# Transformer block: three attention branches, gated merge, layer norms and MLP

A Trainium2 kernel in Tile, and a series of changes to it. Each change is traced through the code, then its result is given.

Weights and inputs arrive by DMA, are split into a rounded high part and a remainder, and TensorE multiplies the parts into fp32 PSUM banks. The main loop walks `items`: each item takes a bank, runs its matmuls, and is evacuated at the start of the next item into `slot` tiles, of which there are `NSLOT`, 42. Between the projections and within them `step` advances the generators `sb_head`, `dil_head` and `da_block`, which it admits by bank weight against `BANKS` and by a minimum `gap` of steps. Tile supplies the semaphores; slots and banks of a tag are given out in the order of first writes in the code, so a tile for which every possible release stands behind it never gets its slot.

## The inputs

The reference program's inputs, by name, type and shape:

~~~text
x: float32 [1, 512, 1024]
p: float32 [1, 1, 512, 256]
w_in: float32 [1, 1024, 10752]
da_lambda: float32 [1, 4, 64]
da_norm: float32 [1, 128]
w_branch_da: float32 [1, 512, 1024]
w_branch_sb: float32 [1, 512, 1024]
w_branch_dil: float32 [1, 512, 1024]
w_out: float32 [1, 1024, 1024]
ln1_g: float32 [1, 1024]
ln1_b: float32 [1, 1024]
w_up: float32 [1, 1024, 4096]
w_down: float32 [1, 4096, 1024]
w_ple_gate: float32 [1, 1024, 1024]
w_ple: float32 [1, 256, 1024]
ln2_g: float32 [1, 1024]
ln2_b: float32 [1, 1024]
rel_bias: float32 [32, 16]
~~~

## The kernel

This version passes the check below. Parts that the changes do not touch are left out, as marked.

~~~python
import math
from collections import deque
from contextlib import ExitStack
import numpy as np
import concourse.bass as bass
from concourse import mybir
from concourse.masks import make_identity
F32 = mybir.dt.float32
F32R = mybir.dt.float32r
BF16 = mybir.dt.bfloat16
AF = mybir.ActivationFunctionType
OP = mybir.AluOpType
S = 512
D = 1024
P = 128
FF = 4096
ALPHA = 2.0 ** 0.25
EPS = 1e-5
LAM_INIT = 0.8 - 0.6 * math.exp(0.0)
NEG = -1.0e30
REL_BUCKETS = 32
REL_MAX_DIST = 2048
OFF = {}
_o = 0
for _n, _s in (("da_q", 512), ("da_k", 512), ("da_v", 512), ("sb_q", 512), ("sb_k", 512),
               ("sb_v", 512), ("dl_q", 1536), ("dl_k", 1536), ("dl_v", 1536), ("gate", 3072)):
    OFF[_n] = _o
    _o += _s
def main_order():
    o = [("T", "sb_q", 0), ("T", "sb_k", 0), ("T", "sb_q", 1), ("T", "sb_k", 1), ("V", "sb_v", 0)]
    for j in (2, 3):
        o += [("T", "sb_q", j), ("T", "sb_k", j)]
    for h in range(4):
        for g in range(3):
            o += [("T", "dl_q", 4 * g + h), ("T", "dl_k", 4 * g + h)]
            if h == 1:
                o += [("V", "dl_v", g)]
    for h in range(4):
        o += [("T", "da_q", h), ("T", "da_k", h)]
        if h == 1:
            o += [("V", "da_v", 0)]
    for j in range(8):
        for i in range(3):
            o += [("T", "gate", 8 * i + j)]
    return o
def trunk(tc, a, out):
    nc = tc.nc
    es = ExitStack()
    with es:
        big = es.enter_context(tc.tile_pool(name="big", bufs=64))
        ring = es.enter_context(tc.tile_pool(name="ring", bufs=1))
        one = es.enter_context(tc.tile_pool(name="one", bufs=1))
        psum = es.enter_context(tc.tile_pool(name="psum", bufs=1, space=bass.MemoryType.PSUM))
        dram = es.enter_context(tc.tile_pool(name="dram", bufs=1, space=bass.MemoryType.DRAM))
        nc.scalar.preload_act_table_set("natural_log_exp_and_others")
        NSLOT = 42
        uid = [0]
        def nm(s):
            uid[0] += 1
            return f"{s}_{uid[0]}"
        def slot(name, dt=F32):
            return big.tile([P, 512], dt, name=nm(name), tag="s", bufs=NSLOT)
        def small(name, n):
            return one.tile([P, n], F32, name=nm(name), tag=f"sm{n}", bufs=12 if n < 8 else 8)
        def mm_bank():
            return psum.tile([P, 512], F32, name=nm("mm"), tag="mm", bufs=2)
        def at_bank():
            return psum.tile([P, 512], F32, name=nm("at"), tag="at", bufs=6)
        def mm3(ps, wh, wl, xh, xl, start, stop):
            nc.tensor.matmul(ps, wh, xh, start=start, stop=False, skip_group_check=True)
            nc.tensor.matmul(ps, wh, xl, start=False, stop=False, skip_group_check=True)
            nc.tensor.matmul(ps, wl, xh, start=False, stop=stop, skip_group_check=True)
        flip = [0]
        def cp(o, i):
            flip[0] ^= 1
            if flip[0]:
                nc.scalar.copy(o, i)
            else:
                nc.vector.tensor_copy(o, i)
        def split_psum(ps, name, scale=1.0):
            h = slot(name + "h", F32R)
            lo = slot(name + "l", F32R)
            nc.scalar.activation(h, ps, AF.Copy, scale=scale)
            nc.vector.scalar_tensor_tensor(lo, ps, scale, h.bitcast(F32), op0=OP.mult, op1=OP.subtract)
            return h, lo
        def sub_hi(o, ps, sc, hi):
            nc.vector.scalar_tensor_tensor(o, ps, sc, hi.bitcast(F32), op0=OP.mult, op1=OP.subtract)
        A, B = slice(0, 64), slice(64, 128)
        def evac_stacked(ps, name, sc):
            ta, tb = slot(name + "a", F32R), slot(name + "b", F32R)
            nc.scalar.activation(ta[A], ps[A], AF.Copy, scale=sc)
            nc.scalar.activation(tb[B], ps[B], AF.Copy, scale=sc)
            sub_hi(ta[B], ps[A], sc, ta[A])
            sub_hi(tb[A], ps[B], sc, tb[B])
            return ta, tb
        def evac_twice(ps, name, sc):
# ... lines 97 to 101 left out
            sub_hi(lb[B], ps[B], sc, tb[B])
            nc.scalar.copy(ta[B], ta[A].bitcast(F32))
            nc.vector.tensor_copy(la[B], la[A].bitcast(F32))
            nc.scalar.copy(tb[A], tb[B].bitcast(F32))
            nc.vector.tensor_copy(lb[A], lb[B].bitcast(F32))
            return (ta, la), (tb, lb)
        def mm_pair(ps, st, tw, side, cs, cm, start, stop):
            hi, lo = tw[side]
            nc.tensor.matmul(ps, st[side][:, cs], hi[:, cm], start=start, stop=False, skip_group_check=True)
            nc.tensor.matmul(ps, st[side][:, cs], lo[:, cm], start=False, stop=stop, skip_group_check=True)
        RING, RAW, NSUM = 7, 4, 3
        ORDERED, AHEAD = 17, 4
        loads, sums, chunks, placed = [], [], [], []
        st = {"dma": 0, "sum": 0, "split": 0}
        def load(src, w, own=False):
            s = {"src": src, "w": w, "uses": 0, "own": own}
            loads.append(s)
            return s
        def total(s1, s2):
            s = {"of": (s1, s2), "w": s1["w"], "uses": 0}
            s1["uses"] += 1
            s2["uses"] += 1
            sums.append(s)
            return s
        def chunk_of(s):
            c = {"from": s, "w": s["w"]}
            s["uses"] += 1
            chunks.append(c)
            return c
        def chunk(src, w):
            return chunk_of(load(src, w))
        def fill():
            while st["dma"] < len(loads):
                s = loads[st["dma"]]
                if not s["own"]:
                    if len(placed) >= RAW and placed[-RAW]["uses"]:
                        break
                    placed.append(s)
                if s["own"]:
                    s["raw"] = slot("rawx")[:, :s["w"]]
                else:
                    r = ring.tile([P, 1024], F32, name=nm("raw"), tag="raw", bufs=RAW)
                    s["raw"] = r[:, :s["w"]]
                if 0 < st["dma"] < ORDERED:
                    with tc.issue_after(st["load"]):
                        i = nc.sync.dma_start(s["raw"], s["src"])
                else:
                    i = nc.sync.dma_start(s["raw"], s["src"])
                st["load"] = getattr(i, "ins", i)
                if st["dma"] == AHEAD:
                    tc.add_manual_dep(st["load"], st["warm"].name, mybir.DependencyInfo(
                        mybir.DependencyClass.Sync, mybir.DependencyReason.DATA), reason="first loads alone")
                st["dma"] += 1
                add()
            add()
        def add():
            while st["sum"] < len(sums) and (st["sum"] < NSUM or sums[st["sum"] - NSUM]["uses"] == 0):
                s = sums[st["sum"]]
                if any("raw" not in x for x in s["of"]):
                    break
                r = ring.tile([P, 1024], F32, name=nm("wsum"), tag="wsum", bufs=NSUM)
                s["raw"] = r[:, :s["w"]]
                nc.vector.tensor_add(s["raw"], s["of"][0]["raw"], s["of"][1]["raw"])
                for x in s["of"]:
                    x["uses"] -= 1
                st["sum"] += 1
        tie = []
        def issue_split():
            with ExitStack() as ties:
                for i in tie:
                    ties.enter_context(tc.issue_after(i))
                split_next()
        def split_next():
            c = chunks[st["split"]]
            w = c["w"]
            if c.get("dst") is None:
                h = ring.tile([P, 1024], F32R, name=nm("wh"), tag="wh", bufs=RING)
                lo = ring.tile([P, 1024], F32R, name=nm("wl"), tag="wl", bufs=RING)
                parts = [(h[:, :w], lo[:, :w], 0, w)]
                c["h"], c["l"] = parts[0][:2]
            else:
                parts = c["dst"]
            for h, lo, a0, a1 in parts:
                raw = c["from"]["raw"][:, a0:a1]
                nc.scalar.copy(h, raw)
                i = nc.vector.tensor_sub(lo, raw, h.bitcast(F32))
                st["low"] = getattr(i, "ins", i)
            c["from"]["uses"] -= 1
            st["split"] += 1
        def pump(limit, most=2):
            n = 0
            while n < most and st["split"] < len(chunks) and st["split"] < limit + RING:
                fill()
                issue_split()
                n += 1
            fill()
        items = []
        def item(cs, mm, ev, need=None, bank=None):
            items.append({"c": cs, "mm": mm, "ev": ev, "need": need, "bank": bank})
        xhT = one.tile([P, 8, 512], F32R, name="xhT", tag="XH", bufs=1)
        xlT = one.tile([P, 8, 512], F32R, name="xlT", tag="XL", bufs=1)
# ... lines 203 to 205 left out
        def x_chunk(k):
            c = chunk_of(load(xt[:, k, :], 512, True))
            c["dst"] = [(xh[k], xl[k], 0, 512)]
            c["h"] = None
        T = {}
        V = {}
        gate_raw = {}
        scale = {"da_q": 0.125, "sb_q": 0.125, "dl_q": 128.0 ** -0.5}
        def t_item(nt, name, j):
            w = a["wt"][nt - 2]
            cs = [chunk(w.rearrange("p k m -> p (k m)"), 1024)]
            def mm(ps):
                c = cs[0]
                for k in range(8):
                    s = slice(k * P, k * P + P)
                    mm3(ps, c["h"][:, s], c["l"][:, s], xh[k], xl[k], k == 0, k == 7)
                    if k == 3:
                        yield
            item(cs, mm, t_evac(name, j))
        def t_evac(name, j):
            def ev(ps):
                sc = scale.get(name, 1.0)
                if name in ("sb_k", "da_q"):
                    T[name, j] = evac_stacked(ps, name, sc)
                elif name in ("sb_q", "da_k"):
                    T[name, j] = evac_twice(ps, name, sc)
                elif name == "gate":
                    t = slot("graw")
                    cp(t, ps)
# ... lines 235 to 248 left out
        def first_item():
            w = a["w0"].rearrange("p k m -> p (k m)")
            cs = {}
            for k in range(8):
                x_chunk(k)
                if k in (0, 1, 3, 5, 7):
                    n = 256 if k in (0, 7) else 512
                    c = chunk_of(load(w[:, 256 * k:256 * k + n], n, True))
                    for i in range(n // 256):
                        cs[k + i] = (c, 256 * i)
            def mm(ps):
                for k in range(8):
                    c, o = cs[k]
                    for i, (m, x) in enumerate((("h", xh), ("l", xh), ("h", xl))):
                        for t in range(2):
                            nc.tensor.matmul(ps[t], c[m][:, o + t * P:o + t * P + P], x[k], start=k == 0 and i == 0,
                                             stop=k == 7 and i == 2, skip_group_check=True)
            def ev(ps):
                for t in range(2):
                    t_evac(*order[t][1:])(ps[t])
# ... lines 269 to 316 left out
        def gate_sig(i, j):
            t = gate_raw.pop(8 * i + j)
            with tc.issue_after(last_exp[0]):
                nc.scalar.activation(t, t, AF.Sigmoid)
            sg[i, j] = t
# ... lines 322 to 330 left out
                def mm(ps, i=i):
                    c = c2 if i == 2 else c1
                    for k in range(4):
                        s = slice(((i % 2) * 4 + k) * P, ((i % 2) * 4 + k) * P + P)
                        h, lo = oTs[4 * i + k]
                        mm3(ps, c["h"][:, s], c["l"][:, s], h, lo, k == 0, k == 3)
# ... lines 337 to 354 left out
        LEAD = 2
# ... lines 356 to 373 left out
        def ln_consts(g, b):
            for n in (g, b):
                t = [slot(n) for _ in range(2)]
                for h in range(2):
                    src = a[n]
                    nc.gpsimd.dma_start(t[h], bass.AP(tensor=src.tensor, offset=src.offset + 512 * h,
                                                      ap=[[0, P], [1, 512]]))
                lnc[n] = t
        def layer_norm(ts, g, b, fin):
            s6 = one.tile([P, 2, 6], F32, name=nm("bn6"), tag="bn6", bufs=3)
# ... lines 384 to 392 left out
            for h in range(2):
                nc.vector.scalar_tensor_tensor(ts[h], ts[h], r, lnc[b][h], op0=OP.mult, op1=OP.add)
                fin(h, ts[h])
        def layer_norm_act(ts, sm, g, b, fin):
            sq = small("lsq", 2)
            junk = slot("junk")
# ... lines 399 to 408 left out
            def rest():
                for h in range(2):
                    nc.vector.scalar_tensor_tensor(ts[h], ts[h], r, lnc[b][h], op0=OP.mult, op1=OP.add)
                    fin(h, ts[h])
            return rest
        xn = {}
        def load_xn(tt):
            for h in range(2):
                t = slot("xn")
                nc.gpsimd.dma_start(t, a["xn"][:, tt, 512 * h:512 * h + 512])
                xn[tt, h] = t
# ... lines 420 to 424 left out
                    def mm(ps, tt=tt, cs=cs):
                        for k in range(8):
                            c = cs[k // 2]
                            s = slice((k % 2) * 512, (k % 2) * 512 + 512)
                            h, lo = merged[k]
                            q = slice(tt * P, tt * P + P)
                            nc.tensor.matmul(ps, h[:, q], c["h"][:, s], start=k == 0, stop=False)
                            nc.tensor.matmul(ps, h[:, q], c["l"][:, s], start=False, stop=False)
                            nc.tensor.matmul(ps, lo[:, q], c["h"][:, s], start=False, stop=k == 7)
                    def ev(ps, tt=tt, half=half):
                        y = xn.pop((tt, half))
                        nc.vector.scalar_tensor_tensor(y, y, ALPHA, ps, op0=OP.mult, op1=OP.add)
                        x1[tt, half] = y
                        if half:
                            pending.append(ln1_gen(tt))
                    item(cs if tt == 3 else [], mm, ev, need=cs)
        def ln1_gen(tt):
            def fin(h, t):
                pass
# ... lines 444 to 446 left out
            if not x1T:
                bh = one.tile([P, 8, 512], F32R, name="x1hT", tag="XH", bufs=1)
                bl = one.tile([P, 8, 512], F32R, name="x1lT", tag="XL", bufs=1)
# ... lines 450 to 467 left out
                    def mm(ps, tt=tt, half=half):
                        c = cs[half]
                        for k in range(2):
                            s = slice(k * 512, k * 512 + 512)
                            q = slice(tt * P, tt * P + P)
                            h, lo = pTs[k]
                            nc.tensor.matmul(ps, h[:, q], c["h"][:, s], start=k == 0, stop=False)
                            nc.tensor.matmul(ps, h[:, q], c["l"][:, s], start=False, stop=False)
                            nc.tensor.matmul(ps, lo[:, q], c["h"][:, s], start=False, stop=k == 1)
                    def ev(ps, tt=tt, half=half):
                        t = slot("ple")
                        cp(t, ps)
                        ple[tt, half] = t
# ... lines 481 to 485 left out
                    def mm(ps, tt=tt, cs=cs):
                        for k in range(8):
                            c = cs[k // 2]
                            s = slice((k % 2) * 512, (k % 2) * 512 + 512)
                            q = slice(tt * P, tt * P + P)
                            nc.tensor.matmul(ps, x1T[k][:, q], c["h"][:, s], start=k == 0, stop=False)
                            nc.tensor.matmul(ps, x1T[k][:, q], c["l"][:, s], start=False, stop=False)
                            nc.tensor.matmul(ps, x1Tl[k][:, q], c["h"][:, s], start=False, stop=k == 7)
                    def ev(ps, tt=tt, half=half):
                        g = slot("sg2")
                        nc.scalar.activation(g, ps, AF.Sigmoid)
                        nc.vector.tensor_mul(g, g, ple.pop((tt, half)))
                        t = x1[tt, half]
                        nc.vector.scalar_tensor_tensor(t, t, ALPHA, g, op0=OP.mult, op1=OP.add)
                        acc[tt, half] = t
                        if half and tt > 1:
                            nc.vector.tensor_sub(acc[tt - 2, 1], acc[tt - 2, 1], t)
# ... lines 503 to 509 left out
        HB = slice(0, 256)
        HC = slice(256, 512)
        def mlp_items():
            nb = 7
            def up(f, free=True):
                c = chunk(a["wu"][f].rearrange("p k m -> p (k m)"), 1024)
                def mm(ps):
                    for k in range(8):
                        s = slice(k * P, k * P + P)
                        mm3(ps, c["h"][:, s], c["l"][:, s], x1T[k], x1Tl[k], k == 0, k == 7)
# ... lines 520 to 531 left out
                return c
            def split(t, cols=slice(0, 512)):
                h = slot("hh", F32R)
                lo = slot("hl", F32R)
                nc.scalar.copy(h[:, cols], t[:, cols])
                nc.vector.tensor_sub(lo[:, cols], t[:, cols], h[:, cols].bitcast(F32))
                return h, lo
# ... lines 539 to 563 left out
            def down(b, p, r, c, free=()):
                last = b == nb - 1
                stays = p in (1, 6, 7)
                def bank():
                    if b == 0:
                        keep[p, r] = at_bank()
                    return keep[p, r]
                def mm(ps):
                    q = slice(r * P, r * P + P)
                    for i in range(2):
                        h, lo = left[2 * b + i, p]
                        s = slice(i * 512, i * 512 + 512)
                        go = i == 0 and (b == 0 or not stays)
                        end = i == 1 and (last or not stays)
                        nc.tensor.matmul(ps, h[:, q], c["h"][:, s], start=go, stop=False, skip_group_check=True)
                        nc.tensor.matmul(ps, h[:, q], c["l"][:, s], start=False, stop=False, skip_group_check=True)
                        nc.tensor.matmul(ps, lo[:, q], c["h"][:, s], start=False, stop=end, skip_group_check=True)
# ... lines 581 to 634 left out
                                def fin(h, y):
                                    (nc.sync if h else nc.scalar).dma_start(
                                        out[0, tt * P:tt * P + P, 512 * h:512 * h + 512], y)
# ... lines 638 to 677 left out
            for b in range(nb):
                wd = a["wd"][b]
                ld = lambda i: load(wd[i].rearrange("p k n -> p (k n)"), 1024)
                up(4 * b + 4)
                s11 = ld(0)
# ... lines 683 to 719 left out
            plain({(i // 2, i % 2): chunk(wd[i].rearrange("p k n -> p (k n)"), 1024) for i in range(4)}, c2, c3, c4)
        wout_at = len(items)
        ple_items()
        wout_items()
        pleg_items()
        mlp_items()
        zero = slot("zero", BF16)
        nc.vector.memset(zero, 0.0)
        warm = at_bank()
        for i in range(9):
            z = nc.tensor.matmul(warm, zero[:, 0:P], zero, start=i == 0, stop=i == 8, skip_group_check=True)
            if i == 4:
                st["warm"] = getattr(z, "ins", z)
        pump(8, 13)
        ident = one.tile([P, P], F32, name="ident")
        make_identity(nc, ident)
        identb = one.tile([P, P], BF16, name="identb")
        mhalf = one.tile([P, 1], F32, name="mhalf")
        nc.vector.memset(mhalf, -0.5)
        ones_f = slot("ones_f")[:, :P]
        nc.gpsimd.memset(ones_f, -1.0)
        ones_r = one.tile([P, P], F32R, name="ones_r")
# ... lines 742 to 744 left out
        tri_r = one.tile([P, P], F32R, name="tri_r")
# ... lines 746 to 749 left out
        mask_b = one.tile([P, 2, P], BF16, name="mask_b")
        def sb_consts():
            nc.vector.tensor_copy(identb, ident)
            nc.vector.tensor_copy(mask_b, mask_f)
            nc.vector.tensor_copy(tri_r, tri_f)
            nc.vector.tensor_copy(ones_r, ones_f)
        pump(8, 1)
        with tc.issue_after(st["low"]):
            sb_consts()
        rel = one.tile([33, 16], F32, name="rel")
        nc.vector.memset(rel, NEG)
        rv = dram.tile([16, 640], F32, name="rv")
        def rel_vec(cols, segs):
            for src, d0, n in segs:
                ps = at_bank()
                nc.tensor.matmul(ps[0:4, :n], rel[:, cols], src, start=True, stop=True)
                sb = slot("rvs")[0:4, :]
                nc.scalar.copy(sb[:, :n], ps[0:4, :n])
                nc.gpsimd.dma_start(rv[cols, d0:d0 + n], sb[:, :n])
                yield
        def shifted(h0, n, m):
            ts = []
            per = 512 // m
            for i in range(0, n, per):
                t = slot("sh")
                s = rv[h0 + i:h0 + i + 1, 0:1]
                nc.gpsimd.dma_start(t.rearrange("p (h m) -> p h m", m=m),
                                    bass.AP(tensor=s.tensor, offset=s.offset,
                                            ap=[[1, P], [640, per], [1, m]]))
                ts.append(t)
            return ts, m
        def turned(ts, m):
            outs = []
            for t in ts:
                f = slot("shf")
                nc.vector.tensor_copy(f.rearrange("p (h m) -> p h m", m=m)[:, :, ::-1],
                                      t.rearrange("p (h m) -> p h m", m=m))
                outs += [f[:, m * e:m * e + m] for e in range(512 // m)]
            return outs
        tab_da = tab_g0 = tab_g1 = tab_g2 = None
        def tables():
            nonlocal tab_g0, tab_g1, tab_g2
            oh = [slot("oh") for _ in range(3)]
            ohd = a["onehot"]
            nc.gpsimd.dma_start(oh[0][:33, :], ohd[:, 0:512])
            nc.gpsimd.dma_start(oh[1][:33, :], ohd[:, 512:1024])
            nc.gpsimd.dma_start(oh[2][:33, :], ohd[:, 1024:1536])
            yield from rel_vec(slice(0, 4), [(oh[0][:33, :], 0, 512), (oh[1][:33, 0:128], 512, 128)])
            yield from rel_vec(slice(4, 8), [(oh[1][:33, 128:512], 0, 384)])
            yield from rel_vec(slice(8, 12), [(oh[2][:33, 0:256], 0, 256)])
            yield from rel_vec(slice(12, 16), [(oh[2][:33, 256:512], 0, 256)])
            tab_g0 = shifted(4, 4, 256)
            tab_g1 = shifted(8, 4, 128)
            tab_g2 = shifted(12, 4, 128)
        def turn_tables():
            nonlocal tab_g0, tab_g1, tab_g2
            tab_g0, tab_g1, tab_g2 = [turned(*t) for t in (tab_g0, tab_g1, tab_g2)]
        def da_tables():
            nonlocal tab_da
            tab_da = shifted(0, 4, 512)
        def turn_da():
            nonlocal tab_da
            tab_da = turned(*tab_da)
        lam = one.tile([P, 1], F32, name="lam")
        gcol = one.tile([P, 1], F32, name="gcol")
        fold = one.tile([P, P], F32, name="fold")
        foldT = one.tile([P, P], F32, name="foldT")
        exf = one.tile([P, 8], F32, name="exf")
        pick = one.tile([P, 64], F32, name="pick")
        lams = []
        def load_consts():
            lamt = slot("lamt")[:, :256].rearrange("p (a b) -> p a b", a=4)
            src = a["da_lambda"]
            nc.sync.dma_start(lamt, bass.AP(tensor=src.tensor, offset=src.offset, ap=[[0, P], [64, 4], [1, 64]]))
            lams.append(lamt)
            nc.sync.dma_start(rel[0:32, :], a["rel"])
            nc.sync.dma_start(gcol, a["da_norm"])
# ... lines 827 to 830 left out
        def make_lam():
            lamt = lams[0]
            lp = one.tile([P, 2], F32, name="lp")
            for i in range(2):
                nc.vector.scalar_tensor_tensor(lamt[:, 2 * i, :], lamt[:, 2 * i, :], 1.0, lamt[:, 2 * i + 1, :],
                                               op0=OP.mult, op1=OP.mult, accum_out=lp[:, i:i + 1])
            nc.scalar.activation(lp, lp, AF.Exp)
            nc.vector.tensor_sub(lam, lp[:, 0:1], lp[:, 1:2])
            nc.vector.tensor_scalar(lam, lam, LAM_INIT, -1.0, op0=OP.add, op1=OP.mult)
            nc.vector.tensor_scalar(gcol, gcol, 1.0 - LAM_INIT, None, op0=OP.mult)
        pTs = {}
        def load_pT():
            raw = one.tile([P, 8, 512], F32, name="pTraw", tag="XL", bufs=1)
            hl = one.tile([P, 8, 512], F32R, name="pThl", tag="XH", bufs=1)
            nc.gpsimd.dma_start(raw[:, 0:2, :], a["pT"])
            nc.scalar.copy(hl[:, 0:2, :], raw[:, 0:2, :])
            nc.vector.tensor_sub(hl[:, 2:4, :], raw[:, 0:2, :], hl[:, 0:2, :].bitcast(F32))
            for k in range(2):
                pTs[k] = (hl[:, k, :], hl[:, 2 + k, :])
        def split_sb(pr):
            h, lo = slot("oTh", F32R), slot("oTl", F32R)
            nc.vector.tensor_copy(h, oT[4 + pr])
            nc.vector.tensor_sub(lo, oT[4 + pr], h.bitcast(F32))
            oTs[4 + pr] = (h, lo)
        def sb_head(hd):
            pr, side = hd // 2, hd % 2
            rs = (A, B)[side]
            while ("sb_q", pr) not in T or ("sb_k", pr) not in T:
                yield
            blk = [(0, 0, 0, 512), (1, 1, 0, 384), (2, 2, 0, 256), (3, 2, 256, 256)]
            bank = [at_bank() for _ in range(3)]
            for kb, bi, c0, n in reversed(blk):
                ps = bank[bi][:, c0:c0 + n]
                mm_pair(ps, T["sb_k", pr], T["sb_q", pr], side, slice(kb * P, kb * P + P), slice(S - n, S),
                        kb != 2, False)
                if kb == 3:
                    nc.tensor.matmul(ps, identb, mask_b.rearrange("p a b -> p (a b)"), start=False, stop=False,
                                     skip_group_check=True)
                else:
                    nc.tensor.matmul(ps[:, 0:P], identb, mask_b[:, 1, :], start=False, stop=False,
                                     skip_group_check=True)
            w = [512, 384, 512]
            sph, spl, later = {}, {}, {}
            for bi in (2, 1, 0):
                n = w[bi]
                ps = bank[bi][:, :n]
                e = slot("e")[:, :n]
                nc.scalar.activation(e, ps, AF.Abs)
                nc.scalar.activation(e, e, AF.Exp, scale=-1.0)
                ln = nc.scalar.activation(e, e, AF.Ln, bias=1.0)
                nc.vector.scalar_tensor_tensor(e, ps, 0.0, e, op0=OP.max, op1=OP.add)
                h = slot("sph", F32R)[:, :n]
                lo = slot("spl", F32R)[:, :n]
                nc.vector.tensor_copy(h, e)
                low = nc.vector.tensor_sub(lo, e, h.bitcast(F32))
                if hd == 0 and bi == 2:
                    tie[:] = [getattr(i, "ins", i) for i in (ln, low)]
                sph[bi], spl[bi] = h, lo
                if bi == 2:
                    later[2] = (256, (h[:, HC], lo[:, HC]))
                    sm = slot("sm")[:, HB]
                    nc.vector.tensor_add(sm, e[:, HB], e[:, HC])
                    hl = slot("smp", F32R)
                    nc.vector.tensor_copy(hl[:, HB], sm)
                    nc.vector.tensor_sub(hl[:, HC], sm, hl[:, HB].bitcast(F32))
                    later[1] = (256, (hl[:, HB], hl[:, HC]))
                elif bi == 1:
                    nc.vector.tensor_add(e[:, 128:384], e[:, 128:384], sm)
                    h = slot("smh", F32R)[:, :n]
                    lo = slot("sml", F32R)[:, :n]
                    nc.vector.tensor_copy(h, e)
                    nc.vector.tensor_sub(lo, e, h.bitcast(F32))
                    later[0] = (384, (h, lo))
                yield
            ah, al = {}, {}
            for kb, bi, c0, n in reversed(blk):
                ps = bank[bi][:, c0:c0 + n]
                for hl in (sph, spl):
                    nc.tensor.matmul(ps, tri_r, hl[bi][:, c0:c0 + n], start=False, stop=False, skip_group_check=True)
                if kb < 3:
                    n2, hl = later[kb]
                    for t in hl:
                        nc.tensor.matmul(bank[bi][:, c0 + n - n2:c0 + n], ones_r, t, start=False, stop=False,
                                         skip_group_check=True)
                if kb == 3:
                    continue
                n = w[bi]
                e = slot("a")[:, :n]
                nc.scalar.activation(e, bank[bi][:, :n], AF.Exp)
                h = slot("ah", F32R)[:, :n]
                lo = slot("al", F32R)[:, :n]
                nc.vector.tensor_copy(h, e)
                nc.vector.tensor_sub(lo, e, h.bitcast(F32))
                ah[bi], al[bi] = h, lo
                if kb != 1:
                    yield
            while ("sb_v", 0, 3) not in V:
                yield
            po = at_bank()
            for kb, bi, c0, n in blk:
                v = V["sb_v", 0, kb][hd // 4][:, hd % 4]
                nc.tensor.matmul(po[:, S - n:S], v.rearrange("p two d -> p (two d)"), ah[bi][:, c0:c0 + n],
                                 start=kb == 0, stop=False, skip_group_check=True)
                nc.tensor.matmul(po[A, S - n:S], v[:, 0, :], al[bi][:, c0:c0 + n], start=False, stop=kb == 3,
                                 skip_group_check=True)
            done = 4 + pr in oT
            if not done:
                oT[4 + pr] = slot("oT")
            t = slot("ot")
            nc.scalar.copy(t[A], po[B, :])
            nc.vector.tensor_add(oT[4 + pr][rs, :], po[A, :], t[A])
            if done:
# ... lines 943 to 947 left out
        def da_block(hd, qb):
            while ("da_q", hd) not in T or ("da_k", hd) not in T:
                yield
            n = (qb + 1) * P
            nk = max(n, 256)
            lg, ssum, mx = [], small("ss", 2), small("mx", 2)
            for m in range(2):
# ... lines 955 to 957 left out
                t = slot("lg")[:, :n]
                nc.vector.tensor_tensor_reduce(out=t, in0=ps[:, :n], in1=tab_da[hd][:, 384 - 128 * qb:512],
                                               scale=1.0, scalar=-3.0e38, op0=OP.add, op1=OP.max,
                                               accum_out=mx[:, m:m + 1])
                lg.append(t)
            nc.vector.tensor_scalar(mx, mx, -1.0, None, op0=OP.mult)
            for m in range(2):
                e = nc.scalar.activation(lg[m], lg[m], AF.Exp, bias=mx[:, m:m + 1], accum_out=ssum[:, m:m + 1])
                last_exp[0] = getattr(e, "ins", e)
            r = small("rr", 2)
            nc.vector.reciprocal(r, ssum)
# ... lines 969 to 978 left out
            yield
            while ("da_v", 0, qb) not in V:
                yield
            yield
            if hd not in da_po:
                da_po[hd] = at_bank()
                da_left[hd] = 4
# ... lines 986 to 991 left out
            scr = one.tile([P, P], F32, name=nm("scr"), tag="scr", bufs=2)
# ... lines 993 to 1012 left out
        def dil_head(hd):
# ... lines 1014 to 1017 left out
            stt = one.tile([P, 2, 8], F32, name=nm("st"), tag="st", bufs=4)
# ... lines 1019 to 1056 left out
            r0 = one.tile([P, 4, 2, 4], F32, name=nm("r0"), tag="r0", bufs=2)
            nc.vector.tensor_mul(r0, stt[:, :, 4:8].rearrange("p a b -> p b a").unsqueeze(3).to_broadcast([P, 4, 2, 4]),
                                 exf[:, None, None, 0:4].to_broadcast([P, 4, 2, 4]))
            r1 = one.tile([P, 4, 2, 4], F32, name=nm("r1"), tag="r1", bufs=2)
# ... lines 1061 to 1068 left out
            sel = one.tile([P, 64], F32, name=nm("sel"), tag="sel", bufs=2)
            nc.vector.tensor_mul(sel, px[:, 0:64], pick)
            oth = one.tile([P, 2, 8], F32, name=nm("ot"), tag="ot", bufs=2)
            nc.vector.tensor_reduce(oth[:, :, 0:4], sel[:, 0:32].rearrange("p (b a c) -> p a c b", b=4, a=2),
                                    axis=mybir.AxisListType.X, op=OP.add)
            nc.vector.tensor_reduce(oth[:, :, 4:8], sel[:, 32:64].rearrange("p (c a b) -> p a b c", c=4, a=2),
                                    axis=mybir.AxisListType.X, op=OP.add)
            mxx = small("mxx", 8)
            nc.vector.tensor_max(mxx, stt[:, 0, :], oth[:, 0, :])
            ex = one.tile([P, 2, 8], F32, name=nm("ex"), tag="ex", bufs=2)
# ... lines 1079 to 1085 left out
            nc.vector.tensor_mul(mxx, mxx, ex[:, 0, :])
            for qb, (bi, c0, n) in enumerate(pos):
                nc.vector.tensor_scalar(L0[bi][:, c0:c0 + n], L0[bi][:, c0:c0 + n], mxx[:, 4 + qb:5 + qb], None,
                                        op0=OP.mult)
            for c in range(4):
# ... lines 1091 to 1093 left out
            src0 = {}
            for qb, (bi, c0, n) in enumerate(pos):
                for j in range(n // P):
                    src0[qb, qb + 1 - n // P + j] = L0[bi][:, c0 + j * P:c0 + j * P + P]
            t0 = []
            for half in range(2):
                tp = at_bank()
                lst = [(kb, qb) for kb in (2 * half, 2 * half + 1) for qb in (kb, kb + 1) if qb < 4]
                for i, (kb, qb) in enumerate(lst):
                    nc.tensor.transpose(tp[:, i * P:i * P + P], src0[qb, kb], ident)
                t = slot("pt0")
                cp(t[:, :len(lst) * P], tp[:, :len(lst) * P])
                t0.append(t)
            yield
            t12 = []
            for g in range(2):
# ... lines 1110 to 1114 left out
                cp(t, tp)
                t12.append(t)
            yield
            while any(("dl_v", g, 3) not in V for g in range(3)):
                yield
            po = at_bank()
            hs = slice(hd * P, hd * P + P)
            for kb in range(4):
                n = 256 if kb < 3 else P
                nc.tensor.matmul(po[:, kb * P:kb * P + n], V["dl_v", 0, kb][:, hs],
                                 t0[kb // 2][:, (kb % 2) * 256:(kb % 2) * 256 + n], start=kb == 0, stop=False,
                                 skip_group_check=True)
            for g in range(2):
                for c in range(4):
                    nc.tensor.matmul(po[:, c::4], V["dl_v", 1 + g, c][:, hs], t12[g][:, c * P:c * P + P],
                                     start=False, stop=g == 1 and c == 3, skip_group_check=True)
            oTs[8 + hd] = split_psum(po, "oT")
            yield
        SB_PERIOD, DIL_PERIOD, DA_PERIOD = 2, 1, 1
        pending = []
        waiting = deque()
        for hd in range(8):
            waiting.append((3, sb_head(hd), SB_PERIOD))
        for hd in range(4):
            waiting.append((3, dil_head(hd), DIL_PERIOD))
        for hd in range(4):
            for qb in range(4):
                waiting.append((2, da_block(hd, qb), DA_PERIOD))
        active = []
        BANKS = 8
        HALF = True
        last = [-99]
        gap = [7]
        clock = [0]
        def step():
            clock[0] += 1
            if waiting and sum(e[0] for e in active) + waiting[0][0] <= BANKS and clock[0] - last[0] >= gap[0] \
                    and not (len(waiting) == 20 and active):
                active.append(waiting.popleft() + (clock[0],))
                last[0] = clock[0]
                if len(waiting) <= 20:
                    gap[0] = 1
            for e in list(active):
                if (clock[0] - e[3]) % e[2]:
                    continue
                try:
                    next(e[1])
                except StopIteration:
                    active.remove(e)
            for g in list(pending):
                try:
                    next(g)
                except StopIteration:
                    pending.remove(g)
        DA_TABS = 41
        freed = 8
        prev = None
        for n, it in enumerate(items):
            if n == first_branch[0]:
                while any(4 + k not in oTs for k in range(8)):
                    step()
            if n == first_da[0]:
                while active or waiting:
                    step()
            need = it["need"] or it["c"]
            while any("h" not in c for c in need):
                pump(freed, 1)
            if prev is not None:
                prev[0]["ev"](prev[1])
            pump(freed, 1 if n < 10 and n != 2 else 2)
            if n == 4:
                tie.clear()
                with tc.issue_after(st["load"]):
                    load_consts()
            if n == 10:
                with tc.issue_after(st["low"]):
                    make_lam()
            if n == 13:
                pending.append(tables())
            if n == 22:
                turn_tables()
            if n == DA_TABS:
                da_tables()
            if n == DA_TABS + 4:
                turn_da()
            if n == wout_at - 9:
                load_pT()
            if n == wout_at - 1:
                ln_consts("ln1_g", "ln1_b")
                for tt in range(4):
                    load_xn(tt)
            if n == wout_at + 24:
                ln_consts("ln2_g", "ln2_b")
            if n > 1:
                step()
            ps = it["bank"]() if it["bank"] else mm_bank()
            for _ in it["mm"](ps) or ():
                if HALF:
                    step()
            freed += len(it["c"])
            pump(freed, 0 if n < 10 else 2)
            prev = (it, ps)
            if n + 1 < len(items) and n >= wout_at and pending:
                pass
        prev[0]["ev"](prev[1])
def _bucket(d):
    d = np.maximum(np.asarray(d, np.int64), 0)
    me = REL_BUCKETS // 2
    r = np.log(np.maximum(d, 1).astype(np.float32) / np.float32(me)) / np.float32(math.log(REL_MAX_DIST / me))
    large = me + (r * np.float32(REL_BUCKETS - me)).astype(np.int32)
    return np.where(d < me, d, np.minimum(large, REL_BUCKETS - 1))
def _constants():
    oh = np.zeros((33, 1536), np.float32)
    def fill(c0, n, dist, valid):
        b = np.where(valid, _bucket(dist), 32)
        oh[b, c0 + np.arange(n)] = 1.0
    d = np.arange(640) - 127
    fill(0, 640, d, d >= 0)
# ... lines 1233 to 1245 left out
def _layout(x, p, w_in, da_lambda, da_norm, w_branch_da, w_branch_sb, w_branch_dil, w_out, ln1_g, ln1_b,
# ... lines 1247 to 1251 left out
    for kind, name, j in order:
        if kind == "T":
            c0 = OFF[name] + 128 * j
            tiles.append(w_in[:, c0:c0 + 128].reshape(8, 128, 128).transpose(1, 0, 2))
        else:
            c0 = OFF[name] + 512 * j
            vs.append(w_in[:, c0:c0 + 512].reshape(4, 2, 128, 512).transpose(0, 2, 1, 3))
    def token_major(w):
        k = w.shape[0] // 256
        return c(w.reshape(k, 2, 128, 2, 512).transpose(3, 0, 2, 1, 4))
    def col_tiles(w):
        k, m = w.shape[0] // 128, w.shape[1] // 128
        return c(w.reshape(k, 128, m, 128).transpose(2, 1, 0, 3))
# ... lines 1265 to 1285 left out
def kernel(**inputs):
# ... lines 1287 to 1293 left out
    for name, v in laid.items():
        arrays[f"in_{name}_dram"] = v
        args[name] = nc.dram_tensor(f"in_{name}_dram", v.shape, _mybir.dt.from_np(v.dtype),
                                    kind="ExternalInput").ap()
    out = nc.dram_tensor("out_0_dram", (1, S, D), F32, kind="ExternalOutput").ap()
# ... lines 1299 to 1303 left out
~~~

## The check

Each version is built for the chip and then run in the instruction-level simulator with its race detector on. The run must end, and the outputs must be finite and agree with the reference within bounds. A version can fail by a data race (a PSUM bank conflict among them), a semaphore race, a deadlock, NaN or inf, wrong values, a read of memory that it has not written, or a refusal by the build. The simulator fills memory that was never written with NaN and refuses most reads of bytes that still belong to an earlier tile. Tile gives a tile its slot at its first write; tiles of one tag take their slots in the order in which the code first writes them, while other ready work may be reordered; a deadlock over slots is found when the kernel is built.

## Change 1, to the kernel above

This one passes the check and is taken as given; some later changes start from it.

~~~diff
--- before.py
+++ after.py
@@ -112,7 +112,7 @@
         RING, RAW, NSUM = 7, 4, 3
         ORDERED, AHEAD = 17, 4
         loads, sums, chunks, placed = [], [], [], []
-        st = {"dma": 0, "sum": 0, "split": 0}
+        st = {"dma": 0, "sum": 0, "split": 0, "most": 4}
         def load(src, w, own=False):
             s = {"src": src, "w": w, "uses": 0, "own": own}
             loads.append(s)
@@ -131,7 +131,7 @@
         def chunk(src, w):
             return chunk_of(load(src, w))
         def fill():
-            while st["dma"] < len(loads):
+            while st["dma"] < min(len(loads), st["most"]):
                 s = loads[st["dma"]]
                 if not s["own"]:
                     if len(placed) >= RAW and placed[-RAW]["uses"]:
@@ -149,7 +149,7 @@
                     i = nc.sync.dma_start(s["raw"], s["src"])
                 st["load"] = getattr(i, "ins", i)
                 if st["dma"] == AHEAD:
-                    tc.add_manual_dep(st["load"], st["warm"].name, mybir.DependencyInfo(
+                    tc.add_manual_dep(st["load"], st["cast"].name, mybir.DependencyInfo(
                         mybir.DependencyClass.Sync, mybir.DependencyReason.DATA), reason="first loads alone")
                 st["dma"] += 1
                 add()
@@ -183,7 +183,9 @@
                 parts = c["dst"]
             for h, lo, a0, a1 in parts:
                 raw = c["from"]["raw"][:, a0:a1]
-                nc.scalar.copy(h, raw)
+                cast = nc.scalar.copy(h, raw)
+                if st["split"] == 0:
+                    st["cast"], st["most"] = getattr(cast, "ins", cast), 1 << 30
                 i = nc.vector.tensor_sub(lo, raw, h.bitcast(F32))
                 st["low"] = getattr(i, "ins", i)
             c["from"]["uses"] -= 1
@@ -727,9 +729,7 @@
         nc.vector.memset(zero, 0.0)
         warm = at_bank()
         for i in range(9):
-            z = nc.tensor.matmul(warm, zero[:, 0:P], zero, start=i == 0, stop=i == 8, skip_group_check=True)
-            if i == 4:
-                st["warm"] = getattr(z, "ins", z)
+            nc.tensor.matmul(warm, zero[:, 0:P], zero, start=i == 0, stop=i == 8, skip_group_check=True)
         pump(8, 13)
         ident = one.tile([P, P], F32, name="ident")
         make_identity(nc, ident)
@@ -788,7 +788,7 @@
             return outs
         tab_da = tab_g0 = tab_g1 = tab_g2 = None
         def tables():
-            nonlocal tab_g0, tab_g1, tab_g2
+            nonlocal tab_da, tab_g0, tab_g1, tab_g2
             oh = [slot("oh") for _ in range(3)]
             ohd = a["onehot"]
             nc.gpsimd.dma_start(oh[0][:33, :], ohd[:, 0:512])
@@ -801,15 +801,10 @@
             tab_g0 = shifted(4, 4, 256)
             tab_g1 = shifted(8, 4, 128)
             tab_g2 = shifted(12, 4, 128)
+            tab_da = shifted(0, 4, 512)
         def turn_tables():
-            nonlocal tab_g0, tab_g1, tab_g2
-            tab_g0, tab_g1, tab_g2 = [turned(*t) for t in (tab_g0, tab_g1, tab_g2)]
-        def da_tables():
-            nonlocal tab_da
-            tab_da = shifted(0, 4, 512)
-        def turn_da():
-            nonlocal tab_da
-            tab_da = turned(*tab_da)
+            nonlocal tab_da, tab_g0, tab_g1, tab_g2
+            tab_g0, tab_g1, tab_g2, tab_da = [turned(*t) for t in (tab_g0, tab_g1, tab_g2, tab_da)]
         lam = one.tile([P, 1], F32, name="lam")
         gcol = one.tile([P, 1], F32, name="gcol")
         fold = one.tile([P, P], F32, name="fold")
@@ -1148,8 +1143,7 @@
         clock = [0]
         def step():
             clock[0] += 1
-            if waiting and sum(e[0] for e in active) + waiting[0][0] <= BANKS and clock[0] - last[0] >= gap[0] \
-                    and not (len(waiting) == 20 and active):
+            if waiting and sum(e[0] for e in active) + waiting[0][0] <= BANKS and clock[0] - last[0] >= gap[0]:
                 active.append(waiting.popleft() + (clock[0],))
                 last[0] = clock[0]
                 if len(waiting) <= 20:
@@ -1166,7 +1160,6 @@
                     next(g)
                 except StopIteration:
                     pending.remove(g)
-        DA_TABS = 41
         freed = 8
         prev = None
         for n, it in enumerate(items):
@@ -1181,7 +1174,7 @@
                 pump(freed, 1)
             if prev is not None:
                 prev[0]["ev"](prev[1])
-            pump(freed, 1 if n < 10 and n != 2 else 2)
+            pump(freed, 1 if 2 < n < 10 else 2)
             if n == 4:
                 tie.clear()
                 with tc.issue_after(st["load"]):
@@ -1193,10 +1186,6 @@
                 pending.append(tables())
             if n == 22:
                 turn_tables()
-            if n == DA_TABS:
-                da_tables()
-            if n == DA_TABS + 4:
-                turn_da()
             if n == wout_at - 9:
                 load_pT()
             if n == wout_at - 1:
~~~

## Change 2, on top of change 1

~~~diff
--- before.py
+++ after.py
@@ -1131,7 +1131,7 @@
         for hd in range(8):
             waiting.append((3, sb_head(hd), SB_PERIOD))
         for hd in range(4):
-            waiting.append((3, dil_head(hd), DIL_PERIOD))
+            waiting.append((6, dil_head(hd), DIL_PERIOD))
         for hd in range(4):
             for qb in range(4):
                 waiting.append((2, da_block(hd, qb), DA_PERIOD))
~~~

The change raises the bank weight with which `step` admits each `dil_head` from 3 to 6, leaving `BANKS` at 8 and the other weights alone. Two things are to be checked: whether the `dl_q`, `dl_k` and table tiles that wait for a later `dil_head` fit the `NSLOT` slots, and whether the `at_bank` tiles of every mix of generators that `step` still admits can be released in code order.

`step` admits a generator when the active weights plus its own are at most `BANKS`, 8. One running `sb_head` gives 3 + 6 = 9, so the first `dil_head` is written only after head 7 has ended. Until then every `dl_q`, `dl_k`, `dl_v` and turned table stays held.

On head 6's fifth turn, items up to 26 are evacuated: 10 `dl_q`/`dl_k` and 6 `dl_v` tiles. The tables hold 8, `oTh`/`oTl` of three pairs 6, `sb_v` 4. Head 6 holds `ah` and `al` of bi 2 and 1, then `a` and `ah` of bi 0: 6. Head 7, one turn in, holds `sm` and `smp`. That makes 42, and head 6's `al` of bi 0 is the 43rd.

Head 6's `po` needs that `al` before it frees anything. Head 7's bi 1 tiles stand behind it. Every `dil_head` bank stands behind head 7's `po` in tag `at`, whose first matmul needs head 7's `ah`. Further `dl_v` evacuations queue behind as well, so both `mm` banks stay full. No slot returns.

Verdict: it deadlocks.

Result: the version deadlocked.

~~~text
DeadlockException: Deadlock detected!
Tile pTraw_5281 (needed by I-5283, InstDMACopy from kernel.py::840) is waiting for a slot of tag 'XL' of pool 'one' (bufs=1); all of that tag's slots are held by xlT_71.
Tile mm_464_2096 (needed by I-2097, InstMatmult from kernel.py::70) is waiting for a slot of tag 'mm' of pool 'psum' (bufs=2); all of that tag's slots are held by mm_437_1982, mm_447_2036.
Tile wh_468_2133 (needed by I-2135, InstTensorCopy from kernel.py::186) is waiting for a slot of tag 'wh' of pool 'ring' (bufs=7); all of that tag's slots are held by wh_377_1707, wh_395_1787, wh_409_1850, wh_451_2070, wh_454_2076, wh_458_2084, wh_461_2090.
[cut]
~~~

## Change 3, to the kernel above

~~~diff
--- before.py
+++ after.py
@@ -870,7 +870,7 @@
                     nc.tensor.matmul(ps[:, 0:P], identb, mask_b[:, 1, :], start=False, stop=False,
                                      skip_group_check=True)
             w = [512, 384, 512]
-            sph, spl, later = {}, {}, {}
+            sph, spl = {}, {}
             for bi in (2, 1, 0):
                 n = w[bi]
                 ps = bank[bi][:, :n]
@@ -886,32 +886,16 @@
                 if hd == 0 and bi == 2:
                     tie[:] = [getattr(i, "ins", i) for i in (ln, low)]
                 sph[bi], spl[bi] = h, lo
-                if bi == 2:
-                    later[2] = (256, (h[:, HC], lo[:, HC]))
-                    sm = slot("sm")[:, HB]
-                    nc.vector.tensor_add(sm, e[:, HB], e[:, HC])
-                    hl = slot("smp", F32R)
-                    nc.vector.tensor_copy(hl[:, HB], sm)
-                    nc.vector.tensor_sub(hl[:, HC], sm, hl[:, HB].bitcast(F32))
-                    later[1] = (256, (hl[:, HB], hl[:, HC]))
-                elif bi == 1:
-                    nc.vector.tensor_add(e[:, 128:384], e[:, 128:384], sm)
-                    h = slot("smh", F32R)[:, :n]
-                    lo = slot("sml", F32R)[:, :n]
-                    nc.vector.tensor_copy(h, e)
-                    nc.vector.tensor_sub(lo, e, h.bitcast(F32))
-                    later[0] = (384, (h, lo))
                 yield
             ah, al = {}, {}
             for kb, bi, c0, n in reversed(blk):
                 ps = bank[bi][:, c0:c0 + n]
                 for hl in (sph, spl):
                     nc.tensor.matmul(ps, tri_r, hl[bi][:, c0:c0 + n], start=False, stop=False, skip_group_check=True)
-                if kb < 3:
-                    n2, hl = later[kb]
-                    for t in hl:
-                        nc.tensor.matmul(bank[bi][:, c0 + n - n2:c0 + n], ones_r, t, start=False, stop=False,
-                                         skip_group_check=True)
+                for kb2, bi2, d0, n2 in blk[kb + 1:]:
+                    for hl in (sph, spl):
+                        nc.tensor.matmul(bank[bi][:, c0 + n - n2:c0 + n], ones_r, hl[bi2][:, d0:d0 + n2],
+                                         start=False, stop=False, skip_group_check=True)
                 if kb == 3:
                     continue
                 n = w[bi]
~~~

The change drops the pre-summed tiles in `later` from `sb_head` and instead multiplies `ones_r` with the `sph` and `spl` slices of every later key block directly. Two things are to be checked: whether each slice `hl[bi2][:, d0:d0 + n2]` lands on the columns of `bank[bi]` for the same queries, and whether `sph` and `spl`, now read until the last block, keep their slots without blocking later `slot` tiles.

Block `(kb, bi, c0, n)` keeps queries S - n to S in columns c0 to c0 + n. The new matmul writes `bank[bi][:, c0 + n - n2:c0 + n]`, queries S - n2 to S, from `hl[bi2][:, d0:d0 + n2]`, the same queries of kb2. For kb 1, columns 128 to 384 receive both halves of `sph[2]`; for kb 0 the widths are 384, 256, 256; for kb 3 `blk[kb + 1:]` is empty. With `start=False` written columns accumulate (the Trainium skill, "PSUM — Partial Sum Buffer"), ahead of the bank's `AF.Exp`. Each later block is added once.

After its first three turns a head holds 2, 4, 6 `sph`/`spl` tiles, where the kernel, with its sums, held 4, 7, 9 tiles. Block 0's eight matmuls read no `a`, `ah` or `al` of kb 1, so they can run while those wait, and they free all six.

Beside head 7 stand 4 tables, 6 `oTh`/`oTl`, 1 `oT`, 4 `sb_v`: 15. Its third turn needs 17 `dl` + 15 + 7 = 39, its last `al` 19 + 15 + 7 = 41. Both fit 42, and the yields, hence admissions, are unchanged.

Verdict: it passes the check.

Result: the version passed the check.

## Change 4, on top of change 1

~~~diff
--- before.py
+++ after.py
@@ -788,7 +788,7 @@
             return outs
         tab_da = tab_g0 = tab_g1 = tab_g2 = None
         def tables():
-            nonlocal tab_da, tab_g0, tab_g1, tab_g2
+            nonlocal tab_g0, tab_g1, tab_g2
             oh = [slot("oh") for _ in range(3)]
             ohd = a["onehot"]
             nc.gpsimd.dma_start(oh[0][:33, :], ohd[:, 0:512])
@@ -801,10 +801,15 @@
             tab_g0 = shifted(4, 4, 256)
             tab_g1 = shifted(8, 4, 128)
             tab_g2 = shifted(12, 4, 128)
+        def turn_tables():
+            nonlocal tab_g0, tab_g1, tab_g2
+            tab_g0, tab_g1, tab_g2 = [turned(*t) for t in (tab_g0, tab_g1, tab_g2)]
+        def da_tables():
+            nonlocal tab_da
             tab_da = shifted(0, 4, 512)
-        def turn_tables():
-            nonlocal tab_da, tab_g0, tab_g1, tab_g2
-            tab_g0, tab_g1, tab_g2, tab_da = [turned(*t) for t in (tab_g0, tab_g1, tab_g2, tab_da)]
+        def turn_da():
+            nonlocal tab_da
+            tab_da = turned(*tab_da)
         lam = one.tile([P, 1], F32, name="lam")
         gcol = one.tile([P, 1], F32, name="gcol")
         fold = one.tile([P, P], F32, name="fold")
@@ -1160,6 +1165,7 @@
                     next(g)
                 except StopIteration:
                     pending.remove(g)
+        DA_TABS = 41
         freed = 8
         prev = None
         for n, it in enumerate(items):
@@ -1186,6 +1192,10 @@
                 pending.append(tables())
             if n == 22:
                 turn_tables()
+            if n == DA_TABS:
+                da_tables()
+            if n == DA_TABS + 4:
+                turn_da()
             if n == wout_at - 9:
                 load_pT()
             if n == wout_at - 1:
~~~

The change takes `tab_da` out of `tables` and `turn_tables` and builds it in `da_tables` at item 41 and `turn_da` at item 45, keeping the admission rule of `step`. Two things are to be checked: whether `turn_da` has run before any `da_block` indexes `tab_da`, and whether the `slot` tiles of `shifted` and `turned` at those items find slots whose releases do not depend on instructions queued behind them.

`main_order` puts 31 weight items ahead of `da_q`, 0: `first_item`, six for `sb_q`/`sb_k`, 24 for `dl`. Each "V" entry adds four, because `V` is keyed by key blocks 0 to 3 and an item gets one `mm_bank` of 512 fp32 columns. Four entries make 16, so `da_q`, 0 is item 47 and `da_k`, 0 item 48, both in `T` at item 49. `da_block` spins on `while ("da_q", hd) not in T or ("da_k", hd) not in T:` before it indexes `tab_da`, and `turn_da` is written at 45.

The version it starts from holds four turned `tab_da` tiles from item 22; now these four slots are free until 41. There the four `sh` tiles take the same number.

At 45 `turned` writes one `shf` and ends the use of one `sh`, four times. It needs one slot beyond the four: the one that the next `slot` tile obtained there with four tables held. Each copy hands a slot on. The copies read only `sh`, and the DMAs only `rv`, written by `tables`, so no release waits on later code.

Verdict: it passes the check.

Result: the version passed the check.

## Change 5, on top of change 1

This one passes the check and is taken as given; a later change starts from it.

~~~diff
--- before.py
+++ after.py
@@ -865,7 +865,7 @@
                     nc.tensor.matmul(ps[:, 0:P], identb, mask_b[:, 1, :], start=False, stop=False,
                                      skip_group_check=True)
             w = [512, 384, 512]
-            sph, spl, later = {}, {}, {}
+            sph, spl = {}, {}
             for bi in (2, 1, 0):
                 n = w[bi]
                 ps = bank[bi][:, :n]
@@ -881,32 +881,16 @@
                 if hd == 0 and bi == 2:
                     tie[:] = [getattr(i, "ins", i) for i in (ln, low)]
                 sph[bi], spl[bi] = h, lo
-                if bi == 2:
-                    later[2] = (256, (h[:, HC], lo[:, HC]))
-                    sm = slot("sm")[:, HB]
-                    nc.vector.tensor_add(sm, e[:, HB], e[:, HC])
-                    hl = slot("smp", F32R)
-                    nc.vector.tensor_copy(hl[:, HB], sm)
-                    nc.vector.tensor_sub(hl[:, HC], sm, hl[:, HB].bitcast(F32))
-                    later[1] = (256, (hl[:, HB], hl[:, HC]))
-                elif bi == 1:
-                    nc.vector.tensor_add(e[:, 128:384], e[:, 128:384], sm)
-                    h = slot("smh", F32R)[:, :n]
-                    lo = slot("sml", F32R)[:, :n]
-                    nc.vector.tensor_copy(h, e)
-                    nc.vector.tensor_sub(lo, e, h.bitcast(F32))
-                    later[0] = (384, (h, lo))
                 yield
             ah, al = {}, {}
             for kb, bi, c0, n in reversed(blk):
                 ps = bank[bi][:, c0:c0 + n]
                 for hl in (sph, spl):
                     nc.tensor.matmul(ps, tri_r, hl[bi][:, c0:c0 + n], start=False, stop=False, skip_group_check=True)
-                if kb < 3:
-                    n2, hl = later[kb]
-                    for t in hl:
-                        nc.tensor.matmul(bank[bi][:, c0 + n - n2:c0 + n], ones_r, t, start=False, stop=False,
-                                         skip_group_check=True)
+                for kb2, bi2, d0, n2 in blk[kb + 1:]:
+                    for hl in (sph, spl):
+                        nc.tensor.matmul(bank[bi][:, c0 + n - n2:c0 + n], ones_r, hl[bi2][:, d0:d0 + n2],
+                                         start=False, stop=False, skip_group_check=True)
                 if kb == 3:
                     continue
                 n = w[bi]
@@ -1160,6 +1144,7 @@
                     next(g)
                 except StopIteration:
                     pending.remove(g)
+        DA_TABS = 41
         freed = 8
         prev = None
         for n, it in enumerate(items):
~~~

## Change 6, on top of change 5

~~~diff
--- before.py
+++ after.py
@@ -28,10 +28,10 @@
     _o += _s
 def main_order():
     o = [("T", "sb_q", 0), ("T", "sb_k", 0), ("T", "sb_q", 1), ("T", "sb_k", 1), ("V", "sb_v", 0)]
-    for j in (2, 3):
-        o += [("T", "sb_q", j), ("T", "sb_k", j)]
     for h in range(4):
         for g in range(3):
+            if h == 1 and g < 2:
+                o += [("T", "sb_q", 2 + g), ("T", "sb_k", 2 + g)]
             o += [("T", "dl_q", 4 * g + h), ("T", "dl_k", 4 * g + h)]
             if h == 1:
                 o += [("V", "dl_v", g)]
@@ -1123,11 +1123,12 @@
         BANKS = 8
         HALF = True
         last = [-99]
-        gap = [7]
+        gap = [6]
         clock = [0]
         def step():
             clock[0] += 1
-            if waiting and sum(e[0] for e in active) + waiting[0][0] <= BANKS and clock[0] - last[0] >= gap[0]:
+            if waiting and sum(e[0] for e in active) + waiting[0][0] <= BANKS and clock[0] - last[0] >= gap[0] \
+                    and not (len(waiting) == 20 and active):
                 active.append(waiting.popleft() + (clock[0],))
                 last[0] = clock[0]
                 if len(waiting) <= 20:
@@ -1144,7 +1145,6 @@
                     next(g)
                 except StopIteration:
                     pending.remove(g)
-        DA_TABS = 41
         freed = 8
         prev = None
         for n, it in enumerate(items):
~~~

The change moves the last two `sb_q`/`sb_k` pairs in `main_order` among the second-head `dl` items, shortens `gap` to 6, holds the first `dil_head` until nothing is active, and drops the unused `DA_TABS`. Two things are to be checked: whether `dl_q` and `dl_k` tiles held until the last `sb_head` ends fit `NSLOT`, and whether weight layout and item-number triggers still match the new order.

`main_order` now makes `sb_q`, 3 and `sb_k`, 3 items 21 and 22, so head 6 can score from item 23. A turn comes every two steps and an item gives two, so its fifth turn falls on item 27, with 10 `dl_q`/`dl_k` and 6 `dl_v` tiles evacuated. `not (len(waiting) == 20 and active)` keeps these 16 until head 7 ends. Tables hold 8, `oTh`/`oTl` 6, `sb_v` 4.

At kb 1 head 6 holds `ah`, `al` of bi 2 and `a`, `ah` of bi 1; its `sph`/`spl` can go, read by matmuls already able to run. Head 7, two turns in, holds two `sph` and two `spl`. That is 16 + 8 + 6 + 4 + 4 + 4 = 42, and head 6's next `al` is the 43rd. Head 6's `po` starts with `ah[0]`, behind that `al`. Head 7's four tiles are last read by block 0, after its `sph[0]`, also behind. `dil_head` waits for both heads.

The layout holds, as `_layout` walks `order`; triggers 13 and 22 still precede any `dil_head`. The slot circle has no exit.

Verdict: it deadlocks.

Result: the version deadlocked.

~~~text
DeadlockException: Deadlock detected!
Tile pTraw_5249 (needed by I-5251, InstDMACopy from kernel.py::840) is waiting for a slot of tag 'XL' of pool 'one' (bufs=1); all of that tag's slots are held by xlT_71.
Tile al_406_1941 (needed by I-1943, InstTensorTensor from kernel.py::902) is waiting for a slot of tag 's' of pool 'big' (bufs=42); all of that tag's slots are held by a_404_1938, ah_397_1892, ah_405_1940, al_398_1893, dl_k_144_745, dl_k_176_885, dl_k_201_1002, dl_k_279_1323, dl_k_384_1822, dl_q_133_686, dl_q_159_818, dl_q_187_933, dl_q_265_1255, dl_q_376_1780, dl_v_288_1375, dl_v_299_1438, dl_v_310_1500, dl_v_324_1561, dl_v_395_1882, dl_v_403_1930, oTh_157_802, oTh_282_1337, oTh_371_1758, oTl_158_803, oTl_283_1338, oTl_372_1759, sb_v_101_513, sb_v_116_585, sb_v_122_625, sb_v_85_432, shf_342_1 [cut]
[cut]
~~~

## Change 7, on top of change 1

~~~diff
--- before.py
+++ after.py
@@ -28,10 +28,10 @@
     _o += _s
 def main_order():
     o = [("T", "sb_q", 0), ("T", "sb_k", 0), ("T", "sb_q", 1), ("T", "sb_k", 1), ("V", "sb_v", 0)]
-    for j in (2, 3):
-        o += [("T", "sb_q", j), ("T", "sb_k", j)]
     for h in range(4):
         for g in range(3):
+            if h == 1 and g < 2:
+                o += [("T", "sb_q", 2 + g), ("T", "sb_k", 2 + g)]
             o += [("T", "dl_q", 4 * g + h), ("T", "dl_k", 4 * g + h)]
             if h == 1:
                 o += [("V", "dl_v", g)]
@@ -1139,11 +1139,12 @@
         BANKS = 8
         HALF = True
         last = [-99]
-        gap = [7]
+        gap = [6]
         clock = [0]
         def step():
             clock[0] += 1
-            if waiting and sum(e[0] for e in active) + waiting[0][0] <= BANKS and clock[0] - last[0] >= gap[0]:
+            if waiting and sum(e[0] for e in active) + waiting[0][0] <= BANKS and clock[0] - last[0] >= gap[0] \
+                    and not (len(waiting) == 20 and active):
                 active.append(waiting.popleft() + (clock[0],))
                 last[0] = clock[0]
                 if len(waiting) <= 20:
~~~

The change moves the last two `sb_q`/`sb_k` pairs in `main_order` behind the first-head `dl` items, shortens `gap` to 6, and keeps the first `dil_head` waiting until nothing is active. Two things are to be checked: whether `_layout` and `t_item` index the tiles of `wt` by the same order, and whether `sb_head` tiles, its `later` sums included, fit `NSLOT` beside waiting `dl` projections and all turned tables.

`_layout` appends one entry to `tiles` per "T" of `order`, and `t_item` reads `a["wt"][nt - 2]`, past the two entries that feed `first_item`. Those two stay in front and the "V" entries keep their sequence, so weights and items agree.

`sb_k`, 3 is now item 22, in `T` at item 23, and head 6's fifth turn comes eight steps later, at item 27. By then 10 `dl_q`/`dl_k` and 6 `dl_v` tiles wait for `dil_head`, which the new condition holds until head 7 ends. Turned tables hold 8, `oTh`/`oTl` 6, `sb_v` 4. Head 6 holds `ah`, `al` of bi 2 and 1 and `a`, `ah` of bi 0: 6.

Head 7, two turns in, can give back `sph`, `spl` and `smp` of banks 2 and 1 by matmuls that are ready. Its `smh` and `sml` go into bank 0 after `sph[0]`, not yet written: 2 more. All 42 are held, and head 6's `al` of bi 0 finds none. Head 6's `po` needs that `al`, `sph[0]` stands behind it, and `dil_head` behind head 7's `po`: a closed circle.

Verdict: it deadlocks.

Result: the version deadlocked.

~~~text
DeadlockException: Deadlock detected!
Tile pTraw_5281 (needed by I-5283, InstDMACopy from kernel.py::840) is waiting for a slot of tag 'XL' of pool 'one' (bufs=1); all of that tag's slots are held by xlT_71.
Tile al_441_1993 (needed by I-1995, InstTensorTensor from kernel.py::918) is waiting for a slot of tag 's' of pool 'big' (bufs=42); all of that tag's slots are held by a_439_1990, ah_427_1931, ah_437_1982, ah_440_1992, al_428_1932, al_438_1983, dl_k_152_753, dl_k_188_903, dl_k_215_1025, dl_k_299_1349, dl_k_412_1856, dl_q_141_700, dl_q_169_831, dl_q_199_951, dl_q_283_1282, dl_q_402_1809, dl_v_308_1401, dl_v_321_1469, dl_v_334_1530, dl_v_348_1591, dl_v_425_1921, dl_v_435_1974, oTh_167_815, oTh_302_1363, oTh_397_1787, oTl_168_816, oTl_303_1364, oTl_398_1788, sb_v_107_528, sb_v_124_599, sb_v_130_6 [cut]
[cut]
~~~
